# A change to a kernel

A Trainium2 kernel in raw Bass. Each change is traced through the code before it is run; then its result is given, and at the end why.

## The inputs

From the reference program:

~~~python
D_MODEL = 1024
BATCH = 1
SEQ = 256
DEPTH = 1
CHUNK = 64
D_MIX = D_MODEL
D_SSM = D_MIX // 2
SSM_GROUP = 16
N_SSM_GROUPS = D_SSM // SSM_GROUP
SSM_STATE = 64
D_ATT = D_MIX - D_SSM
HEAD_DIM = 64
N_HEADS = D_ATT // HEAD_DIM
Q_BLOCK = 128
N_EXPERTS = 64
TOP_K = 8
N_EXPERT_GROUPS = 8
TOPK_GROUPS = 4
D_EXPERT = 256
D_SHARED = 256
ROUTED_SCALE = 2.5
TOKEN_BLOCK = 128
EPS = 1e-6
DT_MIN = 1e-3
DT_MAX = 1e-1
LAMBDA_RE_MAX = -1e-4
kernel_name = "hymba_s5_stickbreak_moe_block"
_drawn_inputs = setup_inputs
def setup_inputs(seed: int = 0) -> dict:
    key = jax.random.key(seed)
    ks = jax.random.split(key, 32)
    f32 = jnp.float32
    L, G, P, H = DEPTH, N_SSM_GROUPS, SSM_STATE, SSM_GROUP
    nrm = lambda k, shape, s: jax.random.normal(k, shape, f32) * s
    gain = lambda k, shape: 1.0 + 0.01 * jax.random.normal(k, shape, f32)
    d_in = D_SSM + 3 * D_ATT
    return {
        "x": jax.random.normal(ks[0], (BATCH, SEQ, D_MODEL), f32),
        "g_mix": gain(ks[1], (L, D_MODEL)),
        "w_in": nrm(ks[2], (L, D_MODEL, d_in), D_MODEL ** -0.5),
        "lam_re": -0.5 + 0.01 * jax.random.normal(ks[3], (L, G, P), f32),
        "lam_im": jnp.pi * jnp.arange(P, dtype=f32)[None, None, :]
                  + 0.01 * jax.random.normal(ks[4], (L, G, P), f32),
        "b_re": nrm(ks[5], (L, G, P, H), (2.0 * H) ** -0.5),
        "b_im": nrm(ks[6], (L, G, P, H), (2.0 * H) ** -0.5),
        "c_re": nrm(ks[7], (L, G, H, P), (2.0 * P) ** -0.5),
        "c_im": nrm(ks[8], (L, G, H, P), (2.0 * P) ** -0.5),
        "d_skip": jax.random.normal(ks[9], (L, D_SSM), f32),
        "log_step": jax.random.uniform(ks[10], (L, G), f32, math.log(DT_MIN), math.log(DT_MAX)),
        "w_glu": nrm(ks[11], (L, D_SSM, D_SSM), D_SSM ** -0.5),
        "b_glu": nrm(ks[12], (L, D_SSM), 0.01),
        "g_q": gain(ks[13], (L, HEAD_DIM)),
        "g_k": gain(ks[14], (L, HEAD_DIM)),
        "g_out_ssm": gain(ks[15], (L, D_SSM)),
        "g_out_att": gain(ks[16], (L, D_ATT)),
        "w_out": nrm(ks[17], (L, D_MIX, D_MODEL), D_MIX ** -0.5),
        "g_ffn": gain(ks[18], (L, D_MODEL)),
        "w_router": nrm(ks[19], (L, D_MODEL, N_EXPERTS), D_MODEL ** -0.5),
        "router_bias": nrm(ks[20], (L, N_EXPERTS), 0.01),
        "e_w1": nrm(ks[21], (L, N_EXPERTS, D_MODEL, D_EXPERT), D_MODEL ** -0.5),
        "e_w3": nrm(ks[22], (L, N_EXPERTS, D_MODEL, D_EXPERT), D_MODEL ** -0.5),
        "e_w2": nrm(ks[23], (L, N_EXPERTS, D_EXPERT, D_MODEL), D_EXPERT ** -0.5),
        "s_w1": nrm(ks[24], (L, D_MODEL, D_SHARED), D_MODEL ** -0.5),
        "s_w3": nrm(ks[25], (L, D_MODEL, D_SHARED), D_MODEL ** -0.5),
        "s_w2": nrm(ks[26], (L, D_SHARED, D_MODEL), D_SHARED ** -0.5),
    }
def setup_inputs(seed=0):
    import zlib
    import numpy as np
    out = dict(_drawn_inputs(seed))
    spreads = {}
    factors = {}
    for name, (base, spread) in spreads.items():
        noise = np.random.default_rng([zlib.crc32(name.encode()), seed]).standard_normal(out[name].shape)
        drawn = base * np.exp(spread * noise) if base else spread * noise
        out[name] = __import__('jax').numpy.asarray(drawn.astype(out[name].dtype))
    for name, factor in factors.items():
        out[name] = (out[name] * factor).astype(out[name].dtype)
    return out
~~~

## The kernel

This version passes the check below. Parts that the changes do not touch are left out, as marked.

~~~python
from contextlib import ExitStack
import numpy as np
import concourse.bass as bass
from concourse import mybir
FP32 = mybir.dt.float32
BF16 = mybir.dt.bfloat16
I32 = mybir.dt.int32
ALU = mybir.AluOpType
ACT = mybir.ActivationFunctionType
AX = mybir.AxisListType
D = 1024
T = 256
DS = 512
KT = D // 128
G, P, H = 32, 64, 16
PR = G // 2
# ... lines 17 to 19 left out
E, TOPK, NG, GE, TOPG = 64, 8, 8, 8, 4
F = 256
# ... lines 22 to 27 left out
N_SMALL = 24
# ... lines 29 to 36 left out
N_AHEAD = 4
FIRST_PLAIN = (N_FIXED + PLAIN_AT) // EB + N_AHEAD
N_NORMAL = FIRST_PLAIN + N_PLAIN // EB
N_LAST = N_SMALL // EB - N_AHEAD
# ... lines 41 to 43 left out
         (6, 4, 5, 0), (1, 2, 3, 6), (4, 5), (0, 1, 2, 3), (6, 4, 5, 0),
         (1, 2, 3, 6), (4, 5, 0, 1), (2, 3, 6, 4))
AT2 = ((0, 1, 2, 3), (4, 5, 0, 1), (2, 3, 4, 5), (0, 1, 2, 3), (4, 5),
         (0, 1, 2, 3), (4, 5, 0, 1), (2, 3), (4, 5, 0, 1), (2, 3, 4, 5),
         (0, 1, 2, 3), (4, 5, 0, 1), (2, 3, 4, 5))
HOME13, HOME2 = (5, 0, 1, 2), (0, 1, 2, 3)
END13, END2 = ((3, 6, 4, 5), (0, 1, 2, 3)), ((4, 5, 0, 1), (2, 3, 4, 5))
assert N_LAST == 2 and N_FIRST == len(AT13) == len(AT2) and FIRST_PLAIN <= N_FIRST < N_NORMAL - 1
def times(rooms, s):
# ... lines 53 to 58 stand in the diff
TWO_PI = 2 * np.pi
PI_DOWN = 3.1415925
ROUND_MAGIC = 12582912.0
RSQRT_MAGIC = 1597463007.0
def two_pi_parts():
    parts, rest = [], TWO_PI
    for bits in (10, 10, 24):
        scale = 2.0 ** (bits - 1 - np.floor(np.log2(abs(rest))))
        part = float(np.round(rest * scale) / scale)
        parts.append(float(np.float32(part)))
        rest -= parts[-1]
    return parts
def build(nc, I, out):
    ctx = ExitStack()
    with ctx:
# ... lines 74 to 88 left out
        ps = [ctx.enter_context(nc.psum_tensor(f"bank{i}", [128, 512], FP32)) for i in range(8)]
# ... lines 90 to 114 left out
        bc_in = par(4 * PR * H)
        Braw, Ct = ([bc_in[:, PR * H * (2 * n + i):PR * H * (2 * n + i + 1)].rearrange("p (r h) -> p r h", r=PR)
# ... lines 117 to 157 left out
        PT = reg_d[:, 2048:2304].rearrange("p (a t) -> p a t", a=2)
        silu_o = [ry(F) for _ in range(2)]
        act_o = [ry(F) for _ in range(2)]
        actT = [ry(F).rearrange("p (j s) -> p j s", j=2) for _ in range(2)]
        actT_s = [ry(F).rearrange("p (j s) -> p j s", j=2) for _ in range(2)]
        w_in = wreg[:, :].rearrange("p (n k c) -> p n k c", n=4, k=KT)
        w_out = wreg[:, 0:8192].rearrange("p (k n) -> p k n", k=KT)
        w_glu = wreg[:, 8192:10240].rearrange("p (k n) -> p k n", k=4)
        sh13 = wreg[:, 10240:14336].rearrange("p (k n) -> p k n", k=KT)
        sh2 = wreg[:, 14336:16384].rearrange("p (j n) -> p j n", j=2)
        xTg = wreg[:, 0:2048].rearrange("p (k s) -> p k s", k=KT)
        y_s = reg_d[:, 0:2048].rearrange("p (a d) -> p a d", a=2)
        ringV = ring[:, :].rearrange("p (s w) -> p s w", s=4)
# ... lines 171 to 177 stand in the diff
            return slot2[s], w2_in[s], li * 16 + 16
        def rooms_of(before, loads, table, home, end=None):
            if end is not None:
                again = set(sum(table is AT13 and END13[:end] or table is AT2 and END2[:end] or (), ()))
                return [loads + (times(table, s) + LOADS_BEHIND - N_FIRST + 1) if s in home else times(table, s) + (s in again)
                        for s in (END13 if table is AT13 else END2)[end]], (END13 if table is AT13 else END2)[end]
            it = 0 if before is None else before + 1
            if isinstance(it, int) and it < N_FIRST:
# ... lines 186 to 228 left out
        iota_rank, wide_offs, unranked = sm(RANKED), sm(2 * N_WIDE), sm(1)
        experts = rx(RANKED).bitcast(I32)
        sorting = w_rt.rearrange("p k e -> p (k e)")
        selx = sorting[:, 0:RANKED]
        depth = sorting[:, RANKED:RANKED + MAX_EXTRA]
        offs = sorting[:, 256:256 + RANKED // 2].bitcast(BF16)
        tot = sorting[:, 384:384 + E]
        beats = gt_c.rearrange("p a i j -> p (a i j)")[0:E, 0:E]
# ... lines 237 to 243 stand in the diff
        v_done v_evac gq_ready qkT_done qkT_act
        Et_ready Bbar_ready G_ready E_done E_act K_done K_evac diag_ready T_zero T_dma V_done V_act VT_done S_ready
        z_done zc_ready e_ready ln_ready sp_ready L_ready zi_done w_ready wm_ready pv_done pv_act
        y5_done y5_gelu  yT_done yT_act yT_dve zg_done sig_ready sqs_ready ys_ready sso_done sso_evac
        opa_done oa_added ops_done h_ready h_part ssh_ready rsh_ready hs_ready hT_done hT_act hT_dve p1_ready rest_ready p2_ready parts_ready lg_done scores_ready mask_ready pos_done slots_ready pgT_done pgT_evac selx_ready
        extra_done route_ready P_ready PG_ready slots_copied rx_ready cnt_done first_done dve_chain pool_chain sh_part sh_up sh_silu sh_act sh_T sh_actT acc_added
        gath_done xa xd gt_done gm_act gm_dve up_done silu_done act_ready t_done actT_ready down_done
        y_act y_dve
        comb_mm out_done""".split()
        S = {n: sem(n) for n in names}
        w13_in = [sem(f"w13_in{s}") for s in range(len(room13))]
        w2_in = [sem(f"w2_in{s}") for s in range(len(room2))]
        def chunked(ap):
            return ap.rearrange("p (c q a) -> p a q c", q=4, a=2)
        def y_bank(a):
            return 2 + 2 * a
        out_v = out.rearrange("p (a d) -> p a d", a=2)
        accV = acc.rearrange("p (a d) -> p a d", a=2)
        block = ctx.enter_context(nc.Block())
        @block.sync
        def _(sp):
            sp.dma_start(first_in[:, :], I["first"]).then_inc(S["params_in"], 16)
            sp.dma_start(xT, I["x_turned"].rearrange("p (k t) -> p k t", k=KT)).then_inc(S["xT_in"], 16)
            wi = I["w_in"].rearrange("n p (k c) -> n p k c", k=KT)
            sp.dma_start(w_in[:, 0, 0:KT // 2], wi[0, :, 0:KT // 2]).then_inc(S["wu_lo"], 16)
            sp.dma_start(w_in[:, 0, KT // 2:KT], wi[0, :, KT // 2:KT]).then_inc(S["wu_hi"], 16)
            sp.dma_start(bc_in, I["bc"]).then_inc(S["bc_in"], 16)
            sp.dma_start(acc[:, :], I["x_chunks"]).then_inc(S["x_in"], 16)
            sp.dma_start(x_nat, I["x_rows"]).then_inc(S["nat_in"], 16)
            for n in (1, 2, 3):
                sp.dma_start(w_in[:, n], wi[n]).then_inc(S[("", "wq_in", "wk_in", "wv_in")[n]], 16)
            sp.wait_ge(S["qk_done"], 2)
            sp.dma_start(w_out, I["w_out"].rearrange("o (k p) n -> p (o k) n", k=KT)).then_inc(S["wo_in"], 16)
            sp.wait_ge(S["qk_done"], 4)
            sp.dma_start(w_glu, I["w_glu"].rearrange("o (k p) n -> p (o k) n", k=4)).then_inc(S["glu_in"], 16)
# ... lines 279 to 283 left out
            sp.dma_start(sh13, I["s_w13"].rearrange("p (k n) -> p k n", k=KT)).then_inc(S["sh_in"], 16)
            sp.dma_start(sh2, I["s_w2"].rearrange("o (p j) n -> (o p) j n", j=2)).then_inc(S["sh_in"], 16)
            w13v = I["e_w13"]
            w2v = I["e_w2"]
            def load13(s, e):
                sp.dma_start(room13[s], w13v[bass.ds(e, 1)].rearrange("o p w -> (o p) w")).then_inc(w13_in[s], 16)
            def load2(s, e):
                sp.dma_start(room2[s], w2v[bass.ds(e, 1)].rearrange("o p w -> (o p) w")).then_inc(w2_in[s], 16)
            def load_batch(experts_of, before):
# ... lines 293 to 296 left out
                sp.wait_ge(S["down_done"], before * 2 + 2)
                for e in range(EB):
                    load2(HOME2[e], experts_of[e])
            def load_end(one, two, plain):
# ... lines 301 to 307 left out
                sp.wait_ge(S["down_done"], N_FIRST * 2)
# ... lines 309 to 311 left out
                sp.wait_ge(S["down_done"], plain * 2 + 2)
                load2(0, one[2])
                load2(1, one[3])
                sp.wait_ge(S["up_done"], plain * NPAIR + 2)
                load13(1, two[1])
                load13(2, two[2])
                sp.wait_ge(S["up_done"], end * NPAIR + 2)
                w13 = w13v[bass.ds(two[3], 1)].rearrange("o p w -> (o p) w")
                sp.dma_start(room13[3][:, 0:2048], w13[:, 0:2048]).then_inc(S["last13_in"], 16)
                sp.dma_start(room13[3][:, 2048:4096], w13[:, 2048:4096]).then_inc(w13_in[3], 16)
# ... lines 322 to 332 stand in the diff
                return [expert(at + step * s) for s in range(EB)]
            sp.wait_ge(S["y5_done"], 2)
            sp.wait_ge(S["zi_done"], NH)
            for s in range(EB):
                load13(s, s)
            for s in range(EB):
                load2(s, s)
            load2(4, EB)
            sp.wait_ge(S["zg_done"], 4)
            sp.dma_start(w_rt, I["w_router"].rearrange("o (p k) e -> (o p) k e", k=KT)).then_inc(S["wr_in"], 16)
            sp.dma_start(bias_bc, I["router_bias"].to_broadcast([128, E])).then_inc(S["bias_in"], 16)
            sp.wait_ge(S["opa_done"], 4)
            sp.dma_start(room13[6][:, 2048:4096], w13v[EB, :, 2048:4096]).then_inc(S["pair_in"], 16)
            sp.dma_start(room13[5][:, 1024:2048], w13v[EB + 2, :, 1024:2048]).then_inc(S["fifth_in"], 16)
            sp.wait_ge(S["ops_done"], 4)
            sp.dma_start(room13[6][:, 0:2048], w13v[EB, :, 0:2048]).then_inc(w13_in[6], 16)
            sp.dma_start(room13[5][:, 0:1024], w13v[EB + 2, :, 0:1024]).then_inc(S["fifth_in"], 16)
            sp.wait_ge(S["sh_part"], 1)
            sp.dma_start(room13[4][:, 0:2048], w13v[EB + 1, :, 0:2048]).then_inc(S["pair_in"], 16)
            sp.wait_ge(S["sh_part"], 2)
            sp.dma_start(room13[4][:, 2048:3072], w13v[EB + 1, :, 2048:3072]).then_inc(S["pair_in"], 16)
# ... lines 354 to 358 left out
            sp.wait_ge(S["up_part"], 1)
            sp.dma_start(room13[0][:, 0:2048], w13v[EB + 3, :, 0:2048]).then_inc(S["part_in"], 16)
# ... lines 361 to 371 left out
            sp.wait_ge(S["down_done"], 2)
# ... lines 373 to 384 left out
            sp.wait_ge(S["down_done"], 4)
# ... lines 386 to 391 left out
            sp.wait_ge(S["down_done"], 6)
# ... lines 393 to 399 left out
            sp.wait_ge(S["down_done"], 6)
# ... lines 401 to 410 left out
            sp.wait_ge(S["down_done"], 8)
# ... lines 412 to 424 left out
            sp.wait_ge(S["down_done"], 10)
            load2(4, e0)
            load2(5, e1)
            sp.wait_ge(S["down_done"], 12)
# ... lines 429 to 434 left out
            sp.wait_ge(S["down_done"], 12)
# ... lines 436 to 445 left out
            sp.wait_ge(S["down_done"], 14)
# ... lines 447 to 459 left out
            sp.wait_ge(S["down_done"], 16)
            load2(2, e0)
            load2(3, e1)
            sp.wait_ge(S["down_done"], 18)
# ... lines 464 to 473 left out
            sp.wait_ge(S["down_done"], 18)
            load2(0, e0)
            load2(1, e1)
            sp.wait_ge(S["down_done"], 20)
# ... lines 478 to 487 left out
            sp.wait_ge(S["down_done"], 20)
            load2(4, e0)
            load2(5, e1)
            sp.wait_ge(S["down_done"], 22)
# ... lines 492 to 501 left out
            sp.wait_ge(S["down_done"], 22)
            load2(2, e0)
            load2(3, e1)
            sp.wait_ge(S["down_done"], 24)
# ... lines 506 to 515 left out
            sp.wait_ge(S["down_done"], 24)
            load2(0, e0)
            load2(1, e1)
            sp.wait_ge(S["down_done"], 26)
            load2(2, e2)
            load2(3, e3)
            x_before = sp.value_load(n_before[0:1, :], min_val=N_NORMAL - 2, max_val=N_NORMAL - 2 + MAX_FULL)
            with sp.Fori(N_FIRST, x_before + 1) as before:
                load_batch(listed(before * EB + (EB + PLAIN_AT - FIRST_PLAIN * EB)), before)
# ... lines 525 to 533 stand in the diff
            def step(ins):
                n[0] += 1
                ins.then_inc(S["pool_chain"], 1)
                pool.wait_ge(S["pool_chain"], n[0])
            step(nc.gpsimd.memset(ident[:, :], 0.0))
            nc.gpsimd.affine_select(out=ident[:, :], in_=ident[:, :], compare_op=ALU.not_equal, fill=1.0,
                                    base=0, pattern=[[-1, 128]], channel_multiplier=1).then_inc(S["ident_ready"], 1)
            nc.gpsimd.memset(Tm, 0.0).then_inc(S["T_zero"], 1)
            step(nc.gpsimd.memset(negtri[:, :], -1.0))
# ... lines 543 to 584 left out
        def _(pe):
            def mm(out_, lhsT, rhs, start=True, stop=True, **kw):
                return nc.tensor.matmul(out_, lhsT, rhs, start=start, stop=stop, **kw)
            for a in range(2):
                for k in range(KT):
                    if a == 0:
                        pe.wait_ge(S["xC_odd"] if k % 2 else S["xC_even"], k // 2 + 1)
                        if k % (KT // 2) == 0:
                            pe.wait_ge(S["wu_hi"] if k else S["wu_lo"], 16)
                    last = mm(ps[a][:, :], hnC[:, k, 128 * a:128 * a + 128], w_in[:, 0, k, :], k == 0, k == KT - 1)
                last.then_inc(S["u_done"], 1)
            def project_qk(n, halves):
                pe.wait_ge(S[("", "wq_in", "wk_in")[n]], 16)
# ... lines 598 to 638 left out
            for n in range(4):
                for i in range(2):
                    for m in range(4):
                        for half in range(2):
                            rows = slice(64 * half, 64 * half + 64)
# ... lines 644 to 646 left out
            pe.wait_ge(S["wv_in"], 16)
# ... lines 648 to 650 left out
            for n in (0, 2, 1, 3):
                for m in range(2):
                    for a in range(2):
                        c0 = 512 * (n // 2) + 128 * (2 * (n % 2) + m)
                        last = nc.tensor.transpose(ps[2 + n][:, 256 * m + 128 * a:256 * m + 128 * a + 128],
                                                   qk[:, a, c0:c0 + 128], ident[:, :])
                last.then_inc(S["qkT_done"], 1)
            def scores_of_pair(m):
                if m >= 2:
                    pe.wait_ge(S["w_ready"], 2 * m - 2)
                for a in range(2):
                    for i in range(2):
                        rows, z = slice(64 * i, 64 * i + 64), ps[2 + (2 * m + i) % 4]
# ... lines 664 to 674 left out
            def values_of_pair(m):
# ... lines 676 to 681 left out
                for a in range(2):
                    for i in range(2):
                        h, rows = 2 * m + i, slice(64 * i, 64 * i + 64)
# ... lines 685 to 690 left out
            def s5_output_pair(n):
# ... lines 692 to 695 left out
                for w, st in enumerate((Sr, Si)):
                    for q in range(4):
                        r = 4 * q + n
                        for i in range(2):
                            rows = slice(64 * i, 64 * i + 64)
# ... lines 701 to 734 left out
            pe.wait_ge(S["wo_in"], 16)
            def project_attention(a):
                for hf in range(2):
                    for k in range(4):
                        last = mm(ps[2 + 2 * a + hf][:, :], mixT[:, 4 + k, 128 * a:128 * a + 128],
                                  w_out[:, 4 + k, 512 * hf:512 * hf + 512], k == 0, k == 3)
                        if a == 0 and hf == 0:
# ... lines 742 to 750 left out
            pe.wait_ge(S["glu_in"], 16)
# ... lines 752 to 761 left out
            def project_state(a, hf):
                n = (0, 1, 7, 6)[2 * a + hf]
                if n == 7:
                    pe.wait_ge(S["sso_evac"], 1)
                for k in range(4):
                    last = mm(ps[n][:, :], mixT[:, k, 128 * a:128 * a + 128],
                              w_out[:, k, 512 * hf:512 * hf + 512], k == 0, k == 3)
                    if a == 0 and hf == 0:
                        sums_of_squares(sqs, 0, k)
                last.then_inc(S["ops_done"], 1)
            def turn_h(a):
                pe.wait_ge(S["h_ready"], a + 1)
                av = acc[:, D * a:D * a + D].rearrange("p (m k) -> p k m", k=KT)
# ... lines 775 to 783 left out
            def shared_up(a, ks):
# ... lines 785 to 788 left out
                elif a == 1 and k in (3, 5):
# ... lines 790 to 795 left out
            pe.wait_ge(S["wr_in"], 16)
# ... lines 797 to 799 left out
            pe.wait_ge(S["sh_in"], 32)
# ... lines 801 to 819 left out
            for w, t in enumerate((pos[:, 0, 0:E], pos[:, 1, 0:E], gate[:, 0, 0:E], gate[:, 1, 0:E])):
# ... lines 821 to 870 left out
            def up(it, p, before, kind, loads=None):
                li, slots = rooms_of(before, loads, AT13, HOME13)
                w13, arrived, count = zip(*(weights13(li[2 * p + i], slots[2 * p + i]) for i in range(2)))
                for i in range(2):
                    pe.wait_ge(arrived[i], count[i])
                if isinstance(before, int) and before == 0 and p == 0:
                    pe.wait_ge(S["pair_in"], 48)
                if isinstance(before, int) and before == 0 and p == 1:
                    pe.wait_ge(S["fifth_in"], 32)
                    pe.wait_ge(S["part_in"], 16)
                for k in range(KT):
                    for i in range(2):
                        e = 2 * p + i
                        if kind == "small":
                            rows, bank = slice(32 * e, 32 * e + 32), ps[0]
                        else:
                            rows, bank = slice(64 * i, 64 * i + 64), ps[p]
                        last = mm(bank[rows, :], xTg[:, k, 32 * e:32 * e + 32] if kind == "small" else xTg[:, k, 64 * e:64 * e + 64],
                                  w13[i][:, k, :], k == 0, k == KT - 1)
                    if before is None and p == 0 and k == KT // 2 - 1:
                        last.then_inc(S["up_part"], 1)
                last.then_inc(S["up_done"], 1)
            def up_all(it, before, loads=None, end=None):
                li, slots = rooms_of(before, loads, AT13, HOME13, end)
                w13, arrived, count = zip(*(weights13(li[e], slots[e]) for e in range(EB)))
                for e in range(EB):
                    if end != 1 or slots[e] != 3:
                        pe.wait_ge(arrived[e], count[e])
                    else:
                        pe.wait_ge(S["last13_in"], 16)
                for k in range(KT):
                    if k == KT // 2 and end == 1:
                        pe.wait_ge(arrived[3], count[3])
# ... lines 904 to 913 left out
            def down(it, a, before, kind, loads=None, end=None):
                li, slots = rooms_of(before, loads, AT2, HOME2, end)
                w2, arrived, landed = zip(*(weights2(li[i], slots[i]) for i in range(EB)))
                if a == 0:
                    pe.wait_ge(S["actT_ready"], it * NPAIR + NPAIR)
                    for e in range(EB):
                        pe.wait_ge(arrived[e], landed[e])
                for hf in range(2):
                    for j in range(2):
                        for e in range(EB):
                            if kind == "small":
                                t = actT[0][:, j, 32 * e:32 * e + 32]
                            else:
# ... lines 927 to 933 stand in the diff
                for a in range(2):
                    nc.tensor.transpose(ps[6 + a][:, 0:128], PG[:, a], ident[:, :]).then_inc(S["gt_done"], 1)
            def combine(it, kind, shared=False):
                for a in range(2):
                    pe.wait_ge(S["y_act"], it * 2 + (a + 1))
                    pe.wait_ge(S["y_dve"], it * 2 + (a + 1))
                    for hf in range(2):
                        bank = ps[y_bank(a) + hf]
                        if shared:
                            pe.wait_ge(S["sh_actT"], 2)
                            for j in range(2):
                                mm(bank[:, :], actT_s[a][:, j, :], sh2[:, j, 512 * hf:512 * hf + 512], j == 0, False)
                        mm(bank[:, :], PT[:, a, :], y_s[:, 0 if kind == "small" else a, 512 * hf:512 * hf + 512],
                           not shared, True).then_inc(S["comb_mm"], 1)
            def down_and_combine_last(it, before, loads):
# ... lines 949 to 968 stand in the diff
                pe.wait_ge(S["xa"], it * 2 + 2)
                pe.wait_ge(S["xd"], it * 2 + 2)
                if kind == "small":
                    combine(before, was, shared)
                    turn_slots(it, kind)
                    up_all(it, before, loads, end)
                else:
                    up(it, 0, before, kind, loads)
# ... lines 977 to 998 left out
                if then is None:
                    pe.wait_ge(S["acc_added"], before * 4 + 4)
                    down_and_combine_last(it, before, loads)
                    return
                for a in range(1 if kind == "small" else 2):
                    if before is None and a == 1:
                        pe.wait_ge(S["route_ready"], 1)
                    elif before is not None:
                        pe.wait_ge(S["acc_added"], before * 4 + (2 * a + 2))
# ... lines 1008 to 1013 left out
            x_before = pe.value_load(n_before[0:1, :], min_val=N_NORMAL - 2, max_val=N_NORMAL - 2 + MAX_FULL)
            x_loads = pe.value_load(n_loads[0:1, :], min_val=N_NORMAL - 2 - LOADS_BEHIND,
                                    max_val=N_NORMAL - 2 - LOADS_BEHIND + MAX_FULL)
            with pe.Fori(N_FIRST - 1, x_before) as before:
                batch(before, loads=before - LOADS_BEHIND)
            batch(x_before, then="small", loads=x_loads)
            batch(x_before + 1, "small", then="small", shared=True, loads=x_loads + 1, end=0)
            batch(x_before + 2, "small", "small", None, loads=x_loads + 1, end=1)
        @block.scalar
        def _(act):
            def copy(out_, in_, scale=1.0):
                return nc.scalar.activation(out_, in_, ACT.Copy, scale=scale)
            act.dma_start(dT[0:H, :], I["d_skip"]).then_inc(S["d_in"], 16)
            act.wait_ge(S["params_in"], 16)
# ... lines 1028 to 1031 left out
            act.wait_ge(S["xT_in"], 16)
            for k in range(1, KT, 2):
                copy(hnC[:, k, :], xT[:, k, :], scale=g_mix[:, k:k + 1]).then_inc(S["xC_odd"], 1)
# ... lines 1035 to 1037 left out
            for i, (arrived, rows, square) in enumerate((("x_in", acc, reg_b), ("nat_in", x_nat, x_nat))):
                act.wait_ge(S[arrived], 16)
                for a in range(2):
                    nc.scalar.activation(square[:, D * a:D * a + D], rows[:, D * a:D * a + D], ACT.Square,
# ... lines 1042 to 1044 left out
            def evac_u(a):
                act.wait_ge(S["u_done"], a + 1)
                copy(uvv[:, a], ps[a][:, :].rearrange("p (g h) -> p g h", g=G), scale=rsx[:, a:a + 1]).then_inc(S["u_evac"], 1)
            evac_u(0)
            evac_u(1)
            def evac_qk(n):
                for a in range(2):
# ... lines 1052 to 1054 left out
                    copy(qk[:, a, 512 * n:512 * n + 512], bank[:, :], scale=rs_nat[:, a:a + 1]).then_inc(S["qk_evac"], 1)
            def evac_v(a):
                act.wait_ge(S["v_done"], a + 1)
                copy(v[:, a, :], ps[6 + a][:, :], scale=rs_nat[:, a:a + 1]).then_inc(S["v_evac"], 1)
            evac_qk(0)
            for n in range(8):
                act.wait_ge(S["E_done"], n + 1)
                copy(Em[:, 512 * n:512 * n + 512], ps[(0, 1, 6, 7)[n % 4]][:, :]).then_inc(S["E_act"], 1)
            act.wait_ge(S["U_ready"], 1)
            for b in range(2):
                act.wait_ge(S["V_done"], b + 1)
                copy(Vs[:, 512 * b:512 * b + 512], ps[b][:, :]).then_inc(S["V_act"], 1)
            evac_qk(1)
            for half in range(2):
                act.wait_ge(S["K_done"], half + 1)
                for m in range(4):
                    copy(Kv[:, 2 * m + half:G:8, :],
# ... lines 1072 to 1074 left out
            for i, n in enumerate((0, 2, 1, 3)):
# ... lines 1076 to 1078 left out
                copy(t[:, m:m + 2, :], ps[2 + n][:, :].rearrange("p (m t) -> p m t", m=2), scale=g).then_inc(S["qkT_act"], 1)
# ... lines 1080 to 1089 left out
            def evac_pv(m):
# ... lines 1091 to 1093 left out
                copy(mixT[:, 4 + m, :].rearrange("p (a q c) -> p a q c", a=2, q=4), src, scale=g_oa[:, m:m + 1]).then_inc(S["pv_act"], 1)
# ... lines 1095 to 1115 left out
            copy(mixV[:, 0], ps[0][:, :].rearrange("p (q m c) -> p q m c", q=4, m=4)).then_inc(S["yT_act"], 1)
# ... lines 1117 to 1120 left out
            for a in range(2):
                act.wait_ge(S["h_ready"], 1 + a)
                nc.scalar.activation(reg_b[:, D * a:D * a + D], acc[:, D * a:D * a + D], ACT.Square,
                                     accum_out=ssx[:, a:a + 1]).then_inc(S["ssh_ready"], 1)
                act.wait_ge(S["hT_done"], a + 1)
                for k in range(4, KT):
                    last = copy(hT[:, k, 128 * a:128 * a + 128], ps[3 + 2 * a][:, 128 * (k - 4):128 * (k - 4) + 128],
# ... lines 1128 to 1135 left out
            copy(parts[0], hs).then_inc(S["p1_ready"], 1)
# ... lines 1137 to 1140 left out
            copy(pgT[:, 0:4, :], ps[7][0:E, :].rearrange("p (w t) -> p w t", w=4))
            copy(pgT[:, 4, :], ps[2][0:E, 0:128]).then_inc(S["pgT_evac"], 1)
            shared_silu(0)
            shared_silu(1)
            def gathered(g, n, small=False):
                act.wait_ge(S["gath_done"], g * 4 + (2 * n + 1))
                w = 128 if small else 256
                for k in (4 * n, 4 * n + 1):
                    last = copy(xTg[:, k, 0:w], ps[6][:, 256 * (k % 2):256 * (k % 2) + w], scale=g_ffn[:, k:k + 1])
# ... lines 1150 to 1153 left out
            def turned(it, p, by=1):
                act.wait_ge(S["t_done"], it * NPAIR + (p + 1))
                copy(actT[p], ps[p][:, 0:256].rearrange("p (j s) -> p j s", j=2)).then_inc(S["actT_ready"], by)
            def y_out(it, a, by=1):
                act.wait_ge(S["down_done"], it * 2 + (a + 1))
                copy(y_s[:, a, 0:512], ps[y_bank(a)][:, :]).then_inc(S["y_act"], by)
# ... lines 1160 to 1162 left out
            copy(parts[1], rest).then_inc(S["p2_ready"], 1)
            for a in range(2):
                act.wait_ge(S["sh_T"], a + 1)
                copy(actT_s[a], ps[2 + a][:, 0:256].rearrange("p (j s) -> p j s", j=2)).then_inc(S["sh_actT"], 1)
            def slots_out(it):
                act.wait_ge(S["gt_done"], it * 2 + 1)
                copy(PT[:, 0, :], ps[6][:, 0:128]).then_inc(S["gm_act"], 1)
            def batch(it, kind="plain", then="plain"):
# ... lines 1171 to 1174 left out
                else:
                    silu(it, 0)
                    slots_out(it)
                    silu(it, 1)
                turned(it, 0, by)
                if then is not None:
                    gathered(it + 1, 0, then == "small")
                if kind != "small":
                    turned(it, 1)
# ... lines 1184 to 1192 stand in the diff
                    y_out(it, 1)
            batch(0)
            act.wait_ge(S["route_ready"], 1)
            x_before = act.value_load(n_before[0:1, :], min_val=N_NORMAL - 2, max_val=N_NORMAL - 2 + MAX_FULL)
            for it in range(1, N_FIRST):
                batch(it, FIRST_BATCHES[it], FIRST_BATCHES[it + 1] if it + 1 < N_FIRST else "plain")
            with act.Fori(N_FIRST, x_before + 1) as it:
                batch(it)
            batch(x_before + 1, then="small")
# ... lines 1202 to 1209 stand in the diff
            def step(ins):
                n[0] += 1
                ins.then_inc(S["dve_chain"], 1)
                dve.wait_ge(S["dve_chain"], n[0])
            def tt(out_, a, b, op):
                return nc.vector.tensor_tensor(out_, a, b, op)
            def ts(out_, a, s1, op0, s2=None, op1=ALU.bypass):
                return nc.vector.tensor_scalar(out_, a, s1, s2, op0, op1)
            def stt(out_, a, s1, b, op0, op1):
                return nc.vector.scalar_tensor_tensor(out=out_, in0=a, scalar=s1, in1=b, op0=op0, op1=op1)
            def rsqrt_of_mean(ss, w, count):
                m, y, t = nm[:, 0:w], ny[:, 0:w], nt[:, 0:w]
                step(ts(m, ss, 1.0 / count, ALU.mult, EPS, ALU.add))
                ts(nh[:, 0:w], m, -0.5, ALU.mult)
                step(ts(y.bitcast(I32), m.bitcast(I32), -0.5, ALU.mult, RSQRT_MAGIC, ALU.add))
                for _ in range(3):
                    step(tt(t, y, y, ALU.mult))
                    step(tt(t, t, nh[:, 0:w], ALU.mult))
                    step(stt(y, t, 1.5, y, ALU.add, ALU.mult))
                return y
            def cmul(outs, x, y, tmps, done=step):
# ... lines 1231 to 1236 left out
                done(tt(outs[1], tc, td, ALU.add))
            nc.vector.memset(negones[:, :], -1.0)
            nc.vector.memset(ones_col, 1.0).then_inc(S["ones_ready"], 1)
            dve.wait_ge(S["params_in"], 16)
# ... lines 1241 to 1245 left out
            step(ts(t1, th, 1.0 / TWO_PI, ALU.mult, ROUND_MAGIC, ALU.add))
            step(ts(t1, t1, ROUND_MAGIC, ALU.subtract))
            for part in two_pi_parts():
                step(stt(th, t1, -part, th, ALU.mult, ALU.add))
            ts(th, th, PI_DOWN, ALU.min, -PI_DOWN, ALU.max).then_inc(S["th_ready"], 1)
            dve.wait_ge(S["xT_in"], 16)
# ... lines 1252 to 1255 left out
            step(ts(cosv, cosv, -2.0, ALU.mult, 1.0, ALU.add))
            tt(lbr, mag, cosv, ALU.mult)
            step(tt(lbi, mag, sinv, ALU.mult))
            ts(t1, lbr, -1.0, ALU.add)
            tt(t2, lr, lr, ALU.mult)
            step(tt(t3, li, li, ALU.mult))
            step(tt(t2, t2, t3, ALU.add))
# ... lines 1263 to 1265 left out
            step(tt(t2, t2, t3, ALU.add))
# ... lines 1267 to 1274 left out
            dve.wait_ge(S["bc_in"], 16)
# ... lines 1276 to 1287 left out
            def products(outs, mats, powers, count, negative, between=None):
# ... lines 1289 to 1305 left out
                return tt(of[1], of[1], flat, ALU.add)
            def token_scales():
                dve.wait_ge(S["ssx_ready"], 4)
                y = rsqrt_of_mean(ssx, 4, D)
# ... lines 1310 to 1331 left out
            dve.wait_ge(S["d_in"], 16)
# ... lines 1333 to 1335 left out
            for a in range(2):
                last = nc.vector.tensor_reduce(ssqk[:, 16 * a:16 * a + 16], sqtmp[:, 1024 * a:1024 * a + 1024].rearrange("p (h d) -> p h d", d=DH),
                                        AX.X, ALU.add)
# ... lines 1339 to 1349 left out
            def scan_turn():
# ... lines 1351 to 1357 left out
                tt(s3[0], s3[0], s3[1], ALU.add)
# ... lines 1359 to 1362 left out
            def scan_piece(n):
                if n == 0:
                    nc.vector.tensor_tensor_scan(scan_t[1], scan_t[6], scan_t[0], 0.0, ALU.mult, ALU.add)
                elif n == 1:
                    step(nc.vector.tensor_tensor_scan(scan_t[3], scan_t[6], scan_t[2], 0.0, ALU.mult, ALU.add))
                elif n == 2:
                    tt(s3[0][:, :, 0:w_], g_r, Rw[0], ALU.mult)
                elif n == 3:
                    tt(s3[2][:, :, 0:w_], g_i, Rw[1], ALU.mult)
                elif n == 4:
                    tt(s3[6][:, :, 0:w_], g_r, Rw[1], ALU.mult)
                elif n == 5:
# ... lines 1375 to 1377 left out
                elif n == 6:
                    tt(s3[4][:, :, 1:C], s3[0][:, :, 0:w_], s3[2][:, :, 0:w_], ALU.subtract)
                elif n == 7:
                    tt(s3[5][:, :, 1:C], s3[6][:, :, 0:w_], s3[7][:, :, 0:w_], ALU.add).then_inc(S["S_ready"], 1)
            dve.wait_ge(S["K_evac"], 8)
            tt(Kv[:, :, 0:H], Kv[:, :, 0:H], Kdiag, ALU.add).then_inc(S["diag_ready"], 1)
# ... lines 1384 to 1396 left out
            for h in range(NH):
# ... lines 1398 to 1403 left out
                elif 2 <= h < 5:
# ... lines 1405 to 1410 left out
            def add_projection(a, hf, bank, col):
                part = acc[:, D * a + 512 * hf:D * a + 512 * hf + 512]
                return stt(part, bank[:, :], rso[:, col + a:col + a + 1], part, ALU.mult, ALU.add)
            def add_attention(a):
                for hf in range(2):
                    dve.wait_ge(S["opa_done"], 2 * a + hf + 1)
                    last = add_projection(a, hf, ps[2 + 2 * a + hf], 2)
# ... lines 1418 to 1436 left out
            def add_state(a, hf):
                dve.wait_ge(S["ops_done"], 2 * a + hf + 1)
                return add_projection(a, hf, ps[(0, 1, 7, 6)[2 * a + hf]], 0)
# ... lines 1440 to 1444 left out
            def scale_h(a):
                dve.wait_ge(S["ssh_ready"], a + 1)
                y = rsqrt_of_mean(ssx[:, a:a + 1], 1, D)
                nc.vector.tensor_copy(rsh[:, a:a + 1], y).then_inc(S["rsh_ready"], 1)
                ts(hs[:, a], acc[:, D * a:D * a + D].rearrange("p (m k) -> p k m", k=KT), y, ALU.mult).then_inc(S["hs_ready"], 1)
# ... lines 1450 to 1460 left out
            dve.wait_ge(S["bias_in"], 16)
            step(tt(biased, scores, bias_bc.unsqueeze(1).to_broadcast([128, 2, E]), ALU.add))
# ... lines 1463 to 1466 left out
            step(tt(gs, m8[:, :, :, 0], m8[:, :, :, 1], ALU.add))
# ... lines 1468 to 1473 left out
            step(tt(gt_c, gt_c, eq_c, ALU.add))
            step(nc.vector.tensor_reduce(rk1, gt_c, AX.X, ALU.add))
            step(ts(gmask, rk1, float(TOPG), ALU.is_lt))
            step(ts(rk1, gmask, -1.0, ALU.add, BIG, ALU.mult))
# ... lines 1478 to 1480 left out
            step(tt(s4, s4, rk1.unsqueeze(3).to_broadcast([128, 2, NG, GE]), ALU.add))
# ... lines 1482 to 1487 left out
            step(nc.vector.tensor_reduce(gsum, gate_r, AX.X, ALU.add))
# ... lines 1489 to 1492 left out
            stt(pos[:, :, 0:E], ps[6][:, 0:2 * E].rearrange("p (a e) -> p a e", a=2), 1.0, mask, ALU.add, ALU.mult)
            stt(tot, ps[6][:, 192:192 + E], 1.0, mask[:, 1], ALU.add, ALU.mult).then_inc(S["slots_ready"], 1)
# ... lines 1495 to 1512 left out
            c = slice(0, E)
            def rank_experts():
# ... lines 1515 to 1517 left out
                step(tt(cnt[c, :], cnt2[c, 0:1], cnt2[c, 1:2], ALU.add))
# ... lines 1519 to 1522 left out
                step(tt(beats, beats, ties, ALU.add))
                step(nc.vector.tensor_reduce(rank[c, :], beats[:, N_FIXED:E], AX.X, ALU.add))
                step(tt(rank[c, :], rank[c, :], unranked[c, :], ALU.add))
# ... lines 1526 to 1529 left out
                ts(depth0[c, :], wide[c, :], 1.0, ALU.add)
# ... lines 1531 to 1533 left out
                for full in range(SLOTS, T // 2, SLOTS):
                    step(stt(more[c, :], most[c, :], float(full), more[c, :], ALU.is_gt, ALU.add))
                nc.vector.tensor_copy(more_b[c, :], more[c, :]).then_inc(S["cnt_done"], 1)
                ts(selx[c, :], iota_rank[c, :], rank[c, :], ALU.is_equal)
                step(ts(lone[c, :], lone[c, :], -1.0, ALU.mult, 1.0, ALU.add))
            def choose_items():
                dve.wait_ge(S["first_done"], 1)
                nc.vector.tensor_copy(first[c, :], ps[5][c, 508:509])
                step(ts(n_full, ps[5][:, 509:510], 1.0 / EB, ALU.mult, 0.5 - 0.5 / EB, ALU.add))
                step(ts(n_full, n_full, ROUND_MAGIC, ALU.add))
                step(ts(n_full, n_full, ROUND_MAGIC, ALU.subtract))
                ts(n_before, n_full, float(N_NORMAL - 2), ALU.add)
                ts(n_loads, n_full, float(N_NORMAL - 2 - LOADS_BEHIND), ALU.add)
# ... lines 1547 to 1552 left out
                step(ts(depth[c, :], depth[c, :], depth0[c, :], ALU.add, -float(SLOTS), ALU.mult))
# ... lines 1554 to 1586 left out
            def y_out(it, a, by=1):
                dve.wait_ge(S["down_done"], it * 2 + (a + 1))
                nc.vector.tensor_copy(y_s[:, a, 512:1024], ps[y_bank(a) + 1][:, :]).then_inc(S["y_dve"], by)
            def slots_out(it):
                dve.wait_ge(S["gt_done"], it * 2 + 2)
                nc.vector.tensor_copy(PT[:, 1, :], ps[7][:, 0:128]).then_inc(S["gm_dve"], 1)
            def add_batch(it, added, order=(0, 1, 2, 3)):
                if added is not None:
                    dve.wait_ge(S["acc_added"], added)
                for n, c in enumerate(order):
                    dve.wait_ge(S["comb_mm"], it * 4 + (n + 1))
                    part = acc[:, 512 * c:512 * c + 512]
                    tt(part, part, ps[2 + c][:, :], ALU.add).then_inc(S["acc_added"], 1)
            def batch(before, kind="plain", then="plain", at=None):
# ... lines 1601 to 1606 left out
                elif isinstance(before, int) and before == 0:
                    add_batch(before, None)
                else:
                    add_batch(before, before * 4)
# ... lines 1611 to 1630 left out
            batch(None, at=first_at[1])
            x_before = dve.value_load(n_before[0:1, :], min_val=N_NORMAL - 2, max_val=N_NORMAL - 2 + MAX_FULL)
            for it in range(1, N_FIRST):
                batch(it - 1, FIRST_BATCHES[it], FIRST_BATCHES[it + 1] if it + 1 < N_FIRST else "plain", first_at[it + 1])
            small_at = N_FIXED + SMALL_AT + N_AHEAD * EB
            with dve.Fori(N_FIRST - 1, x_before) as before:
                batch(before, at=before * EB + (2 * EB + N_FIXED + PLAIN_AT - FIRST_PLAIN * EB))
            batch(x_before, then="small", at=small_at)
# ... lines 1639 to 1645 stand in the diff
    from concourse import mybir as _mybir
    from concourse.bass_utils import run_bass_kernel_spmd as _run
    nc = _bacc.Bacc("TRN2", target_bir_lowering=False, num_devices=1, dynamic_dma_scratch_size=1024)
    get = lambda name: _np.asarray(inputs[name])
    rows = lambda names: _np.concatenate([get(n).reshape(-1, 128, KT, F) for n in names], axis=3).reshape(-1, 128, 2 * KT * F)
    x = get("x").reshape(C, 4, 2, 128, KT)
    by_state = lambda w: w.reshape(PR, 128, -1).transpose(1, 0, 2).reshape(128, -1)
    columns = lambda name: get(name).reshape(-1, 128).T
    half_gain = lambda name: _np.tile(get(name).reshape(DH, 1), (2, 1))
    laid = {
        "x_turned": x.transpose(3, 4, 2, 1, 0).reshape(128, KT * T),
        "x_chunks": x.transpose(1, 0, 2, 3, 4).reshape(128, 2 * D),
        "x_rows": get("x").reshape(2, 128, D).transpose(1, 0, 2).reshape(128, 2 * D),
        "w_in": get("w_in").reshape(128, KT, 4, 512).transpose(2, 0, 1, 3).reshape(4, 128, KT * 512),
        "bc": _np.concatenate([by_state(get(name)) for name in ("b_re", "b_im")] +
                              [by_state(get(name).reshape(G, H, P).transpose(0, 2, 1)) for name in ("c_re", "c_im")], axis=1),
        "d_skip": get("d_skip").reshape(G, H).T,
        "first": _np.concatenate([get("g_mix").reshape(128, KT), get("g_ffn").reshape(128, KT), columns("g_out_ssm"),
                                  columns("g_out_att"), columns("b_glu"), half_gain("g_q"), half_gain("g_k"),
                                  by_state(get("lam_re")), by_state(get("lam_im")),
                                  by_state(_np.repeat(get("log_step").reshape(G, 1), P, axis=1))], axis=1),
# ... lines 1667 to 1673 stand in the diff
    for name in laid:
        a = _np.ascontiguousarray(laid[name])
        arrays[f"in_{name}"] = a
        args[name] = nc.dram_tensor(f"in_{name}", a.shape, _mybir.dt.from_np(a.dtype), kind="ExternalInput").ap()
    out = nc.dram_tensor("out_h", (128, 2 * D), FP32, kind="ExternalOutput").ap()
    build(nc, args, out)
    r = _run(nc, [arrays], core_ids=[0])
    return r.results[0]["out_h"].reshape(4, C, 2, D).transpose(1, 0, 2, 3).reshape(1, T, D)
~~~

## The check

Each version is built for the chip and then run in the instruction-level simulator with its race detector on. The run must end, and the outputs must be finite and agree with the reference within bounds. A version can fail by a data race, a semaphore race, a deadlock, NaN or inf, wrong values, a read of memory that it has not written, or a refusal by the build. The simulator fills memory that was never written with NaN and refuses most reads of bytes that still belong to an earlier tile.

## Change 1, to the kernel above

~~~diff
--- before.py
+++ after.py
@@ -53,6 +53,8 @@
     return sum(s in r for r in rooms)
 LOADS_BEHIND = N_FIRST - 1 - min([times(AT13, s) for s in HOME13] + [times(AT2, s) for s in HOME2])
 MAX_FULL = MAX_EXTRA // EB
+LAST_COLUMNS = ((0, 512), (512, 768), (768, 1024))
+LAST_BANKS = ((2, 4), (3, 5), (6, 7))
 EPS = 1e-6
 ROUTED_SCALE = 2.5
 BIG = 3.0e38
@@ -171,7 +173,7 @@
         room13 = [ringV[:, s, 0:4096] for s in range(4)] + [wreg[:, 10240:14336], reg_ab[:, :], wreg[:, 2048:6144]]
         room2 = [ringV[:, s, 4096:6144] for s in range(4)] + [side[:, 0:2048], wreg[:, 8192:10240]]
         slot13 = [w.rearrange("p (k n) -> p k n", k=KT) for w in room13]
-        slot2 = [w.rearrange("p (f j n) -> p f j n", f=2, j=2) for w in room2]
+        slot2 = [w.rearrange("p (q j n) -> p q j n", q=4, j=2) for w in room2]
         def weights13(li, s):
             return slot13[s], w13_in[s], li * 16 + 16
         def weights2(li, s):
@@ -237,7 +239,7 @@
         ties = eq_c.rearrange("p a i j -> p (a i j)")[0:E, 0:E]
         pos_b, gate_b = sm(2 * EB), sm(2 * EB)
         pos_b, gate_b = (w.rearrange("p (a e) -> p a e", a=2) for w in (pos_b, gate_b))
-        names = """xT_in x_in nat_in params_in d_in bc_in wu_lo wu_hi wq_in wk_in wv_in wo_in glu_in last13_in last_in sh_in pair_in fifth_in part_in up_part wr_in bias_in
+        names = """xT_in x_in nat_in params_in d_in bc_in wu_lo wu_hi wq_in wk_in wv_in wo_in glu_in last13_in last_in last_third_in sh_in pair_in fifth_in part_in up_part wr_in bias_in
         rsx_ready ident_ready negtri_ready iota_ready trib_ready onesb_ready lower_ready
         ones_ready ssx_ready xC_even xC_odd xT_ready
         step_ready a_ready th_ready exps_ready u_done u_evac U_ready qk_done qk_evac qk_normed
@@ -322,11 +324,11 @@
                 load2(2, two[0])
                 load2(3, two[1])
                 sp.wait_ge(S["down_done"], end * 2 + 2)
-                for hf in range(2):
+                for n, (c0, c1) in enumerate(LAST_COLUMNS):
                     for s, e in ((4, two[2]), (5, two[3])):
-                        w = slice(1024 * hf, 1024 * hf + 1024)
+                        w = slice(2 * c0, 2 * c1)
                         sp.dma_start(room2[s][:, w], w2v[bass.ds(e, 1)].rearrange("o p w -> (o p) w")[:, w]).then_inc(
-                            S["last_in"] if hf == 0 else w2_in[s], 16)
+                            (S["last_in"], S["last_third_in"], w2_in[s])[n], 16)
             def expert(at):
                 return sp.value_load(experts[0:1, bass.ds(at, 1)], min_val=0, max_val=E - 1)
             def listed(at, step=1):
@@ -525,9 +527,11 @@
             load_end(listed(SMALL_AT + N_AHEAD * EB), listed(SMALL_AT + N_AHEAD * EB + EB), x_before + 1)
             sp.wait_ge(S["acc_added"], (x_before + (N_LAST + 1)) * 4 + 2)
             sp.dma_start(out_v[:, :, 0:512], accV[:, :, 0:512]).then_inc(S["out_done"], 16)
-            sp.wait_ge(S["acc_added"], (x_before + (N_LAST + 2)) * 4)
-            sp.dma_start(out_v[0:64, :, 512:D], accV[0:64, :, 512:D]).then_inc(S["out_done"], 16)
-            sp.wait_ge(S["out_done"], 48)
+            sp.wait_ge(S["acc_added"], (x_before + (N_LAST + 1)) * 4 + 4)
+            sp.dma_start(out_v[:, :, 512:768], accV[:, :, 512:768]).then_inc(S["out_done"], 16)
+            sp.wait_ge(S["acc_added"], (x_before + (N_LAST + 1)) * 4 + 6)
+            sp.dma_start(out_v[0:64, :, 768:D], accV[0:64, :, 768:D]).then_inc(S["out_done"], 16)
+            sp.wait_ge(S["out_done"], 64)
         @block.gpsimd
         def _(pool):
             n = [0]
@@ -927,7 +931,7 @@
                                 c0 = 64 * (e % 2) + SLOTS * a
                                 t = actT[e // 2][:, j, c0:c0 + SLOTS]
                             last = mm(ps[y_bank(a) + hf][32 * e:32 * e + 32, :], t,
-                                      w2[e][:, hf, j, :], j == 0, j == 1)
+                                      w2[e][:, 2 * hf:2 * hf + 2, j, :], j == 0, j == 1)
                 last.then_inc(S["down_done"], 2 if kind == "small" else 1)
             def turn_slots(it, kind):
                 pe.wait_ge(S["PG_ready"], it + 1)
@@ -949,20 +953,26 @@
                 li, slots = rooms_of(before, loads, AT2, HOME2, 1)
                 w2, arrived, landed = zip(*(weights2(li[i], slots[i]) for i in range(EB)))
                 pe.wait_ge(S["actT_ready"], it * NPAIR + NPAIR)
-                for hf in range(2):
-                    for e in range(2 * hf, 2 * hf + 2):
-                        pe.wait_ge(arrived[e], landed[e])
-                    if hf == 0:
+                for n, (c0, c1) in enumerate(LAST_COLUMNS):
+                    if n == 0:
+                        pe.wait_ge(arrived[0], landed[0])
+                        pe.wait_ge(arrived[1], landed[1])
                         pe.wait_ge(S["last_in"], 32)
+                    elif n == 1:
+                        pe.wait_ge(S["last_third_in"], 32)
+                    else:
+                        pe.wait_ge(arrived[2], landed[2])
+                        pe.wait_ge(arrived[3], landed[3])
+                        pe.wait_ge(S["y_act"], it * 2 + 1)
                     for j in range(2):
                         for e in range(EB):
-                            last = mm(ps[y_bank(0) + hf][32 * e:32 * e + 32, :], actT[0][:, j, 32 * e:32 * e + 32],
-                                      w2[e][:, hf, j, :], j == 0, j == 1)
+                            last = mm(ps[(0, 1, 0)[n]][32 * e:32 * e + 32, 0:c1 - c0], actT[0][:, j, 32 * e:32 * e + 32],
+                                      w2[e][:, c0 // 256:c1 // 256, j, :], j == 0, j == 1)
                     last.then_inc(S["down_done"], 1)
-                for hf in range(2):
-                    pe.wait_ge(S["y_act"], it * 2 + (hf + 1))
+                for n, (c0, c1) in enumerate(LAST_COLUMNS):
+                    pe.wait_ge(S["y_act"], it * 2 + (n + 1))
                     for a in range(2):
-                        mm(ps[y_bank(a) + hf][:, :], PT[:, a, :], y_s[:, 0, 512 * hf:512 * hf + 512]).then_inc(S["comb_mm"], 1)
+                        mm(ps[LAST_BANKS[n][a]][:, 0:c1 - c0], PT[:, a, :], y_s[:, 0, c0:c1]).then_inc(S["comb_mm"], 1)
             def batch(before, kind="plain", was="plain", then="plain", shared=False, loads=None, end=None):
                 it = 0 if before is None else before + 1
                 small = then == "small"
@@ -1184,9 +1194,9 @@
                 if then is not None:
                     gathered(it + 1, 1, then == "small")
                 if then is None:
-                    for hf in range(2):
-                        act.wait_ge(S["down_done"], it * 2 + (hf + 1))
-                        copy(y_s[:, 0, 512 * hf:512 * hf + 512], ps[y_bank(0) + hf][:, :]).then_inc(S["y_act"], 1)
+                    for n, (c0, c1) in enumerate(LAST_COLUMNS):
+                        act.wait_ge(S["down_done"], it * 2 + (n + 1))
+                        copy(y_s[:, 0, c0:c1], ps[(0, 1, 0)[n]][:, 0:c1 - c0]).then_inc(S["y_act"], 1)
                     return
                 y_out(it, 0, by)
                 if kind != "small":
@@ -1202,8 +1212,8 @@
             with act.Fori(2, N_LAST + 1) as s:
                 batch(x_before + s, "small", "small")
             batch(x_before + (N_LAST + 1), "small", None)
-            act.wait_ge(S["acc_added"], (x_before + (N_LAST + 2)) * 4)
-            act.dma_start(out_v[64:128, :, 512:D], accV[64:128, :, 512:D]).then_inc(S["out_done"], 16)
+            act.wait_ge(S["acc_added"], (x_before + (N_LAST + 1)) * 4 + 6)
+            act.dma_start(out_v[64:128, :, 768:D], accV[64:128, :, 768:D]).then_inc(S["out_done"], 16)
         @block.vector
         def _(dve):
             n = [0]
@@ -1639,7 +1649,13 @@
             with dve.Fori(1, N_LAST) as s:
                 batch(x_before + s, "small", "small", s * EB + small_at)
             batch(x_before + N_LAST, "small", None)
-            add_batch(x_before + (N_LAST + 1), (x_before + (N_LAST + 1)) * 4, (0, 2, 1, 3))
+            it = x_before + (N_LAST + 1)
+            dve.wait_ge(S["acc_added"], it * 4)
+            for n, (c0, c1) in enumerate(LAST_COLUMNS):
+                for a in range(2):
+                    dve.wait_ge(S["comb_mm"], it * 4 + (2 * n + a + 1))
+                    part = accV[:, a, c0:c1]
+                    tt(part, part, ps[LAST_BANKS[n][a]][:, 0:c1 - c0], ALU.add).then_inc(S["acc_added"], 1)
 def kernel(**inputs):
     import numpy as _np
     import concourse.bacc as _bacc
@@ -1667,7 +1683,7 @@
         "e_w13": rows(("e_w1", "e_w3")),
         "s_w13": rows(("s_w1", "s_w3"))[0],
     }
-    laid["e_w2"] = _np.asarray(inputs["e_w2"]).reshape(E, 128, 2, 2, 512).transpose(0, 1, 3, 2, 4).reshape(E, 128, 2048)
+    laid["e_w2"] = _np.asarray(inputs["e_w2"]).reshape(E, 128, 2, 4, 256).transpose(0, 1, 3, 2, 4).reshape(E, 128, 2048)
     for name in ("w_glu", "w_out", "w_router", "router_bias", "s_w2"):
         laid[name] = inputs[name]
     arrays, args = {}, {}
~~~

### Trace

1. Hunks in order.
 - Constants: `LAST_COLUMNS` (512, 256, 256 columns) and `LAST_BANKS` (2,4), (3,5), (6,7).
 - `slot2` view: from `(f j n)` with f=2 to `(q j n)` with q=4, n=256.
 - Names: `last_third_in` added.
 - `load_end`: rooms 4 and 5 arrive in three slices on `last_in`, `last_third_in` and `w2_in[s]`.
 - SP tail: three output DMAs; final wait 64.
 - `down`: rhs becomes `w2[e][:, 2 * hf:2 * hf + 2, j, :]`.
 - `down_and_combine_last`: down into banks 0, 1, 0; combine into `LAST_BANKS`.
 - ACT: three copies of y, and the tail DMA covers columns 768 to 1024.
 - DVE: an inline add loop replaces the last `add_batch`.
 - Host: `e_w2` laid as q=4 blocks of 256.

2. Weight layout. The host array splits each row into (j=2, q=4, 256) and turns it to (q, j, 256), so a row's q block sits at 512q and its j half at +256. `slot2` reads exactly that. In `down`, hf=1 takes q 2 and 3: output columns 512 to 1023, as before. For j=0 the elements are two runs of 256 with step 512, 512 in all, matching 512 output columns in the same order. Any whole-row load is unaffected, and a half-row load would still hold hf 0 in columns 0:1024.

3. Is the rhs legal? It is [128, 2, 256] against a 2-D output [32, 512]. An operand is a start address with several step and count pairs after the partition, by the Trainium skill's SBUF page, so this is a legal moving operand of 512 columns. Whether the builder compares dimension lists as well as counts is not on the printed lines. Partition counts (128 contraction rows, 32 output rows) and element counts agree. This stays a small residual doubt.

4. Third slices. `slice(2 * c0, 2 * c1)` gives 0:1024, 1024:1536, 1536:2048: q 0-1, q 2, q 3. The last batch uses `END2[1]` = (2, 3, 4, 5), so e=2 and e=3 use rooms 4 and 5. Each of `last_in` and `last_third_in` gets 2 x 16 = 32, and PE waits 32 on each: only the full total passes. The last slices add 16 to `w2_in[4]` and `w2_in[5]`, one increment per load as before, so `landed[2]` and `landed[3]` keep their counts. At n=0 all of rooms 2 and 3 is awaited. Every slice is awaited before its first read.

5. Last down, it = x_before + 3. Bank 0 previously held the small batch's up result and then its transposed activation, read by `turned` as `ps[p][:, 0:256]`. Can n=0 overwrite it early? PE waits `actT_ready` at `it * NPAIR + NPAIR`, raised by that copy's completion; the activation's readers of the up result precede the transposes that feed it. Bank 1 was last used by a plain pair p=1 on the printed lines, whose `turned(it, 1)` fed an `actT_ready` count awaited by that batch's down. Both banks are free.

6. n=2 reuses bank 0, columns 0:256. `pe.wait_ge(S["y_act"], it * 2 + 1)` stands before it, and ACT's first copy waits for `down_done` it*2+1, raised after n=0 matmuls. So PE needs ACT only for work already enabled: no cycle. n=1 in bank 1 runs beside the copy of bank 0: different banks, no collision. ACT's n=1 copy of bank 1 runs beside the n=2 writes to bank 0, also apart.

7. Accumulation. For each n the order is j=0 for four e, then j=1. Each e owns rows 32e to 32e+31, one quadrant, and a start clears bits per bank and quadrant, by the Trainium skill's PSUM page. So the four open groups do not clear each other. All 128 rows and c1-c0 columns are written before ACT reads them.

8. Combine banks. Banks 2 to 5 are free because PE waited `acc_added` at `before * 4 + 4`, all four adds of the preceding batch. Banks 6 and 7 are new here: they last held the transposed PG of this batch, which ACT and DVE copy into PT. The combine reads `PT[:, a, :]` for both a, already at n=0; the gm waits lie in omitted lines, but the order of both copies before those reads is the same order that frees the banks. For bank 6 there is also a printed line: ACT's y copies come after its slot copy in its queue, and n=2 waits `y_act` +3. Bank 7 is read by DVE; the order that makes `PT[:, 1, :]` valid at n=0 covers it. Gathers into bank 6 were evacuated before `xa` and `xd` passed.

9. `y_s` columns 0:1024 are rewritten by ACT. The prior combine's reads precede this down on PE, and matmuls complete in program order; ACT starts after `down_done`. That combine also waited `y_dve`, so DVE's older write is ordered.

10. Counts. Earlier small batches add 2 to `down_done` and `y_act`, and 4 to `comb_mm` and `acc_added`, leaving bases it*2 and it*4. The last batch produces +1..+3 on the first pair and +1..+6 on the second. DVE waits 2n+a+1: 1, 2, 3, 4, 5, 6, in PE's issue order. No later batch uses these counts, so the extra ones clash with nothing.

11. Does DVE race on acc? `dve.wait_ge(S["acc_added"], it * 4)` keeps the removed function's wait for the preceding adds. The six parts are disjoint: two a by 512, 256, 256 columns. Each add reads one PSUM operand and one SBUF operand of equal width, and the banks read are not those PE is writing: adds on 2/4 run beside combines on 3/5 or 6/7, and each bank is read after its own `comb_mm`.

12. Rebinding `n` in the DVE body replaces the list that `step` indexes. The loop is the final printed DVE code and calls only `tt`, so no later `step` sees an integer. `it` is rebound after its last loop use.

13. Output. SP waits it*4+2, +4, +6; at each, both a of that column range are complete. SP covers 0:512, 512:768 and rows 0:64 of 768:1024; ACT covers rows 64:128 of the rest after +6. Four DMAs give 64, which the final wait demands. Every element leaves once, after its add. One extra semaphore joins a list of roughly 170.

14. Weighing: no fault was met. The riskiest new access is the n=2 down into bank 0, closed by the `y_act` wait at it*2+1, with banks 6 and 7 closed by the PT ordering. Residual doubt sits on the 3-D rhs at the build and the omitted gm waits. The forecast is a pass.

Verdict before the run: it passes the check (chance of passing: 85 in 100).

### Result

The version passed the check.

## Why change 1 passed

A near version failed with a data race:

~~~text
PsumBankConflict: PSUM bank conflict (core 0): DVE READ(bank3) and the earlier PE WRITE(bank3) both use PSUM bank 3, partitions 0-31, and nothing orders them: the earlier instruction is PE instruction #2465 and engine DVE is only synchronized with PE instructions through #2463.
Prior Instruction I-4541 :  PE Matmult wait:S[y_act]>=R[PE_tmp_4538] out=[dt.float32@bank3_set+256:[[512, 128], [1, 256]]] in=[dt.float32@reg_d_set+768:[[2304, 128], [1, 256]], dt.float32@reg_d_set+2048:[[2304, 128], [1, 128]]] start_tensor_calc=True stop_tensor_calc=True tile_size=(128, 128) tile_position=(0, 0)  update:S[comb_mm]++1
[cut]
~~~

From that version to this one:

~~~diff
--- before.py
+++ after.py
@@ -55,4 +55,5 @@
 MAX_FULL = MAX_EXTRA // EB
 LAST_COLUMNS = ((0, 512), (512, 768), (768, 1024))
+LAST_BANKS = ((2, 4), (3, 5), (6, 7))
 EPS = 1e-6
 ROUTED_SCALE = 2.5
@@ -963,7 +964,8 @@
                         pe.wait_ge(arrived[2], landed[2])
                         pe.wait_ge(arrived[3], landed[3])
+                        pe.wait_ge(S["y_act"], it * 2 + 1)
                     for j in range(2):
                         for e in range(EB):
-                            last = mm(ps[(0, 1, 6)[n]][32 * e:32 * e + 32, 0:c1 - c0], actT[0][:, j, 32 * e:32 * e + 32],
+                            last = mm(ps[(0, 1, 0)[n]][32 * e:32 * e + 32, 0:c1 - c0], actT[0][:, j, 32 * e:32 * e + 32],
                                       w2[e][:, c0 // 256:c1 // 256, j, :], j == 0, j == 1)
                     last.then_inc(S["down_done"], 1)
@@ -971,5 +973,5 @@
                     pe.wait_ge(S["y_act"], it * 2 + (n + 1))
                     for a in range(2):
-                        mm(ps[y_bank(a) + c0 // 512][:, c0 % 512:c0 % 512 + c1 - c0], PT[:, a, :], y_s[:, 0, c0:c1]).then_inc(S["comb_mm"], 1)
+                        mm(ps[LAST_BANKS[n][a]][:, 0:c1 - c0], PT[:, a, :], y_s[:, 0, c0:c1]).then_inc(S["comb_mm"], 1)
             def batch(before, kind="plain", was="plain", then="plain", shared=False, loads=None, end=None):
                 it = 0 if before is None else before + 1
@@ -1195,5 +1197,5 @@
                     for n, (c0, c1) in enumerate(LAST_COLUMNS):
                         act.wait_ge(S["down_done"], it * 2 + (n + 1))
-                        copy(y_s[:, 0, c0:c1], ps[(0, 1, 6)[n]][:, 0:c1 - c0]).then_inc(S["y_act"], 1)
+                        copy(y_s[:, 0, c0:c1], ps[(0, 1, 0)[n]][:, 0:c1 - c0]).then_inc(S["y_act"], 1)
                     return
                 y_out(it, 0, by)
@@ -1654,5 +1656,5 @@
                     dve.wait_ge(S["comb_mm"], it * 4 + (2 * n + a + 1))
                     part = accV[:, a, c0:c1]
-                    tt(part, part, ps[y_bank(a) + c0 // 512][:, c0 % 512:c0 % 512 + c1 - c0], ALU.add).then_inc(S["acc_added"], 1)
+                    tt(part, part, ps[LAST_BANKS[n][a]][:, 0:c1 - c0], ALU.add).then_inc(S["acc_added"], 1)
 def kernel(**inputs):
     import numpy as _np
~~~

The easiest place to break is the split of the last 512 columns into two combines. Each combine matmul raises `comb_mm` by one, and DVE adds a part as soon as its own count arrives, while PE goes on to the next part.

In the near version, columns 512:768 and 768:1024 went to `ps[y_bank(a) + c0 // 512]`: both parts used bank 3 for a=0 and bank 5 for a=1, at column offsets 0 and 256. The message shows it: a PE matmul writing `bank3_set+256`, 256 columns wide and waiting on `y_act`, against a DVE read of bank 3 that nothing orders with it. That is the n=2 combine for a=0; the DVE read is likely the add of the n=1 part. Different columns did not help, because the conflict is counted by bank and partitions, as the message says and the Trainium skill's PSUM page states.

`LAST_BANKS = ((2, 4), (3, 5), (6, 7))` gives all six combines separate banks, so an add never meets a later combine. Bank 6 thereby leaves the down stage, where the near version put the third slice; that slice now goes to bank 0, and `pe.wait_ge(S["y_act"], it * 2 + 1)` makes PE wait until ACT has copied the first slice out of that bank.

On a chip. No chip run of this version is shown, and a pass in the simulator leaves that open.

The trace in hindsight. Step 11 decided it: "adds on 2/4 run beside combines on 3/5 or 6/7", each after its own `comb_mm`. Step 6 closed the reuse of bank 0.

Step 10 says "Earlier small batches add 2 to `down_done` and `y_act`"; the printed lines show 2 for `down_done`, while the `by` passed to `y_out` is set in omitted lines. The bases it*2 agree with it.

Step 8 rested on left-out lines for PT and the gathers, and step 5 on left-out pair code. The pass settles these in the simulator, along with the doubt in step 3 over the [128, 2, 256] operand. Step 13 miscounts the semaphores: `names` holds 142, and the seven and six rooms add 13, so there are 155 and not roughly 170.

To carry over. When one combine is split so that adds overlap later matmuls, check that each piece has its own PSUM bank, not merely its own columns, and that a bank reused upstream is awaited until its reader finishes.
